# A change to a kernel

A Trainium2 kernel in Tile for eight cores. Each change is traced through the code before it is run; then its result is given, and at the end why.

## The inputs

From the reference program:

~~~python
D_MODEL = 1024
BATCH = 1
SEQ = 256
DEPTH = 1
MOBA_HEADS = 8
MOBA_HEAD_DIM = 64
MOBA_BLOCK = 256
MOBA_TOPK = 3
MOBA_Q_CHUNK = 64
RG_WIDTH = D_MODEL
RG_BLOCKS = 16
RG_BLOCK_DIM = RG_WIDTH // RG_BLOCKS
RG_CONV = 4
RG_C = 8.0
RG_A_MIN = 0.9
RG_A_MAX = 0.999
DIFF_HEADS = 4
DIFF_HEAD_DIM = 64
DIFF_Q_BLOCK = 128
D_FF = 2816
FFN_CONV = 3
N_BRANCHES = 3
RMS_EPS = 1e-6
MOBA_WIDTH = MOBA_HEADS * MOBA_HEAD_DIM
DIFF_QK_WIDTH = DIFF_HEADS * 2 * DIFF_HEAD_DIM
DIFF_V_WIDTH = DIFF_HEADS * 2 * DIFF_HEAD_DIM
IN_WIDTHS = (MOBA_WIDTH, MOBA_WIDTH, MOBA_WIDTH, DIFF_QK_WIDTH, DIFF_QK_WIDTH, DIFF_V_WIDTH, RG_WIDTH, RG_WIDTH, N_BRANCHES * D_MODEL)
IN_COLS = sum(IN_WIDTHS)
kernel_name = 'hybrid_moba_rglru_diffattn_convffn'
_first_inputs = setup_float32
_narrow_inputs = setup_float32
~~~

The reference program's inputs, by name, type and shape, before any split over the cores:

~~~text
x: bfloat16 [1, 256, 1024]
norm_mix_g: bfloat16 [1, 1024]
w_in: bfloat16 [1, 1024, 8192]
b_gate: bfloat16 [1, 3072]
rg_conv_w: bfloat16 [1, 4, 1024]
rg_conv_b: bfloat16 [1, 1024]
rg_w_a: bfloat16 [1, 16, 64, 64]
rg_b_a: bfloat16 [1, 1024]
rg_w_x: bfloat16 [1, 16, 64, 64]
rg_b_x: bfloat16 [1, 1024]
rg_lambda: bfloat16 [1, 1024]
diff_lq1: bfloat16 [1, 64]
diff_lk1: bfloat16 [1, 64]
diff_lq2: bfloat16 [1, 64]
diff_lk2: bfloat16 [1, 64]
diff_subln_g: bfloat16 [1, 128]
w_branch_a: bfloat16 [1, 512, 1024]
w_branch_b: bfloat16 [1, 1024, 1024]
w_branch_c: bfloat16 [1, 512, 1024]
w_out: bfloat16 [1, 1024, 1024]
norm_ffn_g: bfloat16 [1, 1024]
ffn_up: bfloat16 [1, 1024, 5632]
ffn_conv_w: bfloat16 [1, 3, 5632]
ffn_conv_b: bfloat16 [1, 5632]
ffn_down: bfloat16 [1, 2816, 1024]
final_norm_g: bfloat16 [1024]
~~~

## The kernel

This version passes the check below.

~~~python
import numpy as np
from concourse import mybir
import concourse.bass as bass
from concourse.replica_groups import get_cc_xor_peer_info
bf = mybir.dt.bfloat16
f32 = mybir.dt.float32
f32r = mybir.dt.float32r
ALU = mybir.AluOpType
AF = mybir.ActivationFunctionType
W8 = ("core_a", "core_b", "hbm")
GROUPS = [list(range(8))]
EPS = 1e-6
NEG = -1.0e30
LNEXP = "natural_log_exp_and_others"
GELU = "gelu_apprx_tanh_and_others"
def input_shard_spec():
    return {
        "rg_conv_w": (None, None, W8),
        "rg_conv_b": (None, W8),
        "rg_b_a": (None, W8),
        "rg_b_x": (None, W8),
        "rg_lambda": (None, W8),
        "rg_w_a": (None, W8, None, None),
        "rg_w_x": (None, W8, None, None),
        "w_branch_a": (None, None, W8),
        "w_branch_b": (None, None, W8),
        "w_branch_c": (None, None, W8),
        "w_out": (None, None, W8),
        "ffn_down": (None, W8, None),
    }
def kernel(tc, ins, outs):
    nc = tc.nc
    slopes = np.zeros((8, 128, 4), np.float32)
    for r in range(8):
        slopes[r, :, 0] = 2.0 ** -(r + 1)
        slopes[r, :, 1] = 2.0 ** (-2.0 * (r // 2 + 1))
        slopes[r, :, 2] = 1 - r % 2
        slopes[r, :, 3] = -(r % 2)
    t_slopes = nc.inline_tensor(slopes, name="c_slopes")
    gsum = np.kron(np.full((8, 8), 1.0 / 1024, np.float32), np.eye(16, dtype=np.float32))
    t_gsum = nc.inline_tensor(gsum, name="c_gsum")
    with tc.sbuf_pool(name="sb", bufs=1) as pool, tc.psum_pool(name="ps", bufs=1) as pp:
        with tc.manual_schedule():
            _body(tc, ins, outs[0], pool, pp, t_slopes, t_gsum)
def _body(tc, ins, out, pool, pp, t_slopes, t_gsum):
    nc = tc.nc
    V, A, P, T, S = nc.vector, nc.scalar, nc.gpsimd, nc.tensor, nc.sync
    cnt = [0]
    def sbt(shape, dt=f32, name=None):
        cnt[0] += 1
        return pool.tile(shape, dt, name=name or f"t{cnt[0]}")
    def ps(shape=(128, 512), dt=f32, tag="mm", bufs=4):
        cnt[0] += 1
        return pp.tile(list(shape), dt, name=f"p{cnt[0]}", tag=tag, bufs=bufs)
    def pq(shape=(128, 512), dt=f32):
        return ps(shape, dt, tag="pd")
    xt = sbt([128, 2, 1024], bf)
    xv = ins["x"][0].rearrange("(t p) d -> p t d", p=128)
    gmix = sbt([128, 8], bf)
    S.dma_start(out=xt[:, 0, :], in_=xv[:, 0, :])
    A.dma_start(out=gmix[:], in_=ins["norm_mix_g"][0].rearrange("(p k) -> p k", k=8))
    A.dma_start(out=xt[:, 1, :], in_=xv[:, 1, :])
    A.preload_act_table_set(LNEXP)
    pid = S.partition_id()
    head = S.snap(pid // 2)
    win = ins["w_in"][0].rearrange("(p k) n -> p k n", k=8)
    w_qk = sbt([128, 8, 128], bf)
    w_dqk = sbt([128, 8, 128], bf)
    w_v = sbt([128, 8, 192], bf)
    w_rx = sbt([128, 8, 128], bf)
    w_rg = sbt([128, 8, 128], bf)
    w_g = sbt([128, 3, 8, 128], bf)
    slp = sbt([128, 4], f32)
    vb = sbt([128, 8], bf)
    vb2 = sbt([128, 9], bf)
    wab = sbt([128, 2, 64], bf)
    xs = sbt([128, 2, 128], bf)
    fc = sbt([4, 704], bf)
    cw, cb = ins["ffn_conv_w"][0], ins["ffn_conv_b"]
    S.dma_start(out=w_rx[:], in_=win[:, :, bass.ds(pid * 128 + 3072, 128)])
    S.dma_start(out=wab[:, 0], in_=ins["rg_w_a"][0].rearrange("b p c -> (b p) c"))
    S.dma_start(out=wab[:, 1], in_=ins["rg_w_x"][0].rearrange("b p c -> (b p) c"))
    S.dma_start(out=w_dqk[:, :, 0:64], in_=win[:, :, bass.ds(pid * 64 + 1536, 64)])
    S.dma_start(out=w_dqk[:, :, 64:128], in_=win[:, :, bass.ds(pid * 64 + 2048, 64)])
    S.dma_start(out=w_qk[:, :, 0:64], in_=win[:, :, bass.ds(pid * 64, 64)])
    S.dma_start(out=w_qk[:, :, 64:128], in_=win[:, :, bass.ds(pid * 64 + 512, 64)])
    lqs = ("diff_lq1", "diff_lk1", "diff_lq2", "diff_lk2")
    def lq_load(i):
        S.dma_start(out=vb2[0:64, 4 + i:5 + i], in_=ins[lqs[i]].rearrange("o c -> c o"))
    S.dma_start(out=w_v[:, :, 0:64], in_=win[:, :, bass.ds(pid * 64 + 1024, 64)])
    S.dma_start(out=slp[:], in_=t_slopes[bass.ds(pid, 1), :, :].rearrange("o p c -> (o p) c"))
    lq_load(0)
    S.dma_start(out=w_v[:, :, 64:192], in_=win[:, :, bass.ds(head * 128 + 2560, 128)])
    for i in (1, 2, 3):
        lq_load(i)
    S.dma_start(out=w_rg[:], in_=win[:, :, bass.ds(pid * 128 + 4096, 128)])
    S.dma_start(out=vb2[:, 3:4], in_=ins["diff_subln_g"].rearrange("o c -> c o"))
    for i in range(3):
        S.dma_start(out=w_g[:, i], in_=win[:, :, bass.ds(pid * 128 + 5120 + i * 1024, 128)])
    S.dma_start(out=vb2[:, 0:3], in_=ins["b_gate"][0].rearrange("(i c) -> c i", i=3)[bass.ds(pid * 128, 128), :])
    w_ba = sbt([128, 4, 128], bf)
    S.dma_start(out=w_ba[:], in_=ins["w_branch_a"][0].rearrange("(p k) n -> p k n", k=4))
    w_bc = sbt([128, 4, 128], bf)
    w_bb = sbt([128, 8, 128], bf)
    blocks = [(0, 128), (128, 128), (256, 96), (352, 128), (480, 128), (608, 96)]
    w_o = sbt([128, 8, 128], bf)
    w_up = sbt([128, 8, 704], bf)
    upv = ins["ffn_up"][0].rearrange("(p k) n -> p k n", k=8)
    w_d = sbt([128, 3, 1024], bf)
    gs = sbt([128, 128], f32)
    gfin = sbt([128, 128], bf)
    zw = sbt([128, 512], bf)
    V.memset(zw[:], 0.0)
    epst = sbt([128, 1], f32)
    V.memset(epst[:], EPS)
    neghalf = sbt([128, 1], f32)
    V.memset(neghalf[:], -0.5)
    onesf = sbt([128, 128], f32)
    V.memset(onesf[:], 1.0)
    onesm = sbt([128, 1], bf)
    V.memset(onesm[:], 1.0 / 1024)
    onesd = sbt([128, 128], bf)
    V.memset(onesd[:], 1.0 / 128)
    rxp = sbt([128, 259], bf)
    V.memset(rxp[:, 0:3], 0.0)
    up = sbt([128, 6, 258], bf)
    V.memset(up[:, :, 0:2], 0.0)
    vpid = V.partition_id()
    vhalf = V.snap(vpid % 2)
    ident = sbt([128, 128], f32)
    P.memset(ident[:], 0.0)
    P.affine_select(out=ident[:], in_=ident[:], pattern=[[-1, 128]], compare_op=ALU.not_equal, fill=1.0, base=0, channel_multiplier=1)
    identb = sbt([128, 128], bf)
    P.tensor_copy(identb[:], ident[:])
    P.dma_start(out=vb[:, 7:8], in_=ins["rg_lambda"].rearrange("o c -> c o"))
    P.dma_start(out=vb[:, 0:4], in_=ins["rg_conv_w"][0].rearrange("j c -> c j"))
    P.dma_start(out=vb[:, 4:5], in_=ins["rg_conv_b"].rearrange("o c -> c o"))
    P.dma_start(out=vb[:, 5:6], in_=ins["rg_b_a"].rearrange("o c -> c o"))
    P.dma_start(out=vb[:, 6:7], in_=ins["rg_b_x"].rearrange("o c -> c o"))
    strip = sbt([128, 384], bf)
    P.iota(strip[:], [[1, 384]], base=-128, channel_multiplier=-1, allow_small_or_imprecise_dtypes=True)
    P.affine_select(out=strip[:], in_=strip[:], pattern=[[-1, 384]], compare_op=ALU.is_ge, fill=NEG, base=128, channel_multiplier=1)
    vc = sbt([128, 8], f32)
    sp = sbt([128, 7], f32)
    nb = sbt([128, 2], f32)
    P.tensor_scalar(sp[:, 1:2], vb[:, 7:8], 0.0, -2.0, ALU.max, ALU.mult)
    P.tensor_tensor(sp[:, 1:2], sp[:, 1:2], vb[:, 7:8], ALU.add)
    P.tensor_scalar(sp[:, 0:1], vb[:, 7:8], -1.0, 0.0, ALU.mult, ALU.max)
    wbd = sbt([128, 2, 128], bf)
    P.memset(wbd[:], 0.0)
    ppid = P.partition_id()
    sid = sbt([128, 2, 128], bf)
    E = sbt([128, 1024], bf)
    r_qk = sbt([128, 8, 128], f32r)
    r_dqk = sbt([128, 8, 128], f32r)
    hr = sbt([128, 8, 256], f32r)
    hb = sbt([128, 8, 256], bf)
    ya_all = sbt([128, 4, 256], bf)
    yb_all = [sbt([128, 8, 128], bf) for _ in range(2)]
    yc_all = sbt([128, 8, 128], bf)
    m_all = [sbt([128, 8, 128], bf) for _ in range(2)]
    x_all = [sbt([128, 8, 128], bf) for _ in range(2)]
    q_all = sbt([128, 256], f32r)
    P.memset(q_all[:].bitcast(f32), 0.0)
    ones8 = sbt([128, 128], f32r)
    V.tensor_copy(ones8[:], onesf[:])
    red = [sbt([128, 8, 128], bf) for _ in range(2)]
    f_all = [sbt([128, 8, 128], bf) for _ in range(2)]
    part = [sbt([128, 1024], bf) for _ in range(2)]
    o_in = sbt([128, 128], f32)
    with tc.collective(
        replica_groups=GROUPS,
        shared_outs=[ya_all[:], yc_all[:], q_all[:], o_in[:]] + [t[:] for t in yb_all + m_all + x_all + f_all + red],
        sems=14,
    ) as cc:
        P.tensor_copy(r_dqk[:], w_dqk[:])
        P.tensor_copy(vc[:, 4:5], vb[:, 4:5])
        P.tensor_scalar(nb[:], vb[:, 5:7], -1.0, None, ALU.mult)
        for b in range(2):
            P.tensor_copy(wbd[b * 64:(b + 1) * 64, :, b * 64:(b + 1) * 64], wab[b * 64:(b + 1) * 64])
        def warm(n, cols=512):
            for _ in range(n):
                w = ps()
                T.matmul(w[:, 0:cols], lhsT=zw[:, 0:128], rhs=zw[:, 0:cols], start=True, stop=True)
        warm(5)
        junk = sbt([128, 2, 1024], bf)
        ssq = sbt([128, 2], f32)
        A.activation(junk[:, 0], xt[:, 0], AF.Square, accum_out=ssq[:, 0:1])
        A.activation(junk[:, 1], xt[:, 1], AF.Square, accum_out=ssq[:, 1:2])
        xtv = xt[:].rearrange("s t (p k) -> s t k p", k=8)
        rst = sbt([128, 2], f32)
        A.activation(rst[:], ssq[:], AF.Ln, bias=epst[:], scale=1.0 / 1024)
        A.activation(rst[:], rst[:], AF.Exp, scale=-0.5)
        for t in range(2):
            for h in range(2):
                tp = pq((128, 4, 128), bf)
                for k in range(4):
                    T.transpose(tp[:, k, :], xtv[:, t, 4 * h + k, :], identb[:])
                ks = slice(4 * h, 4 * h + 4)
                V.tensor_tensor(hr[:, ks, t * 128:(t + 1) * 128], tp[:],
                                gmix[:, ks].unsqueeze(2).to_broadcast([128, 4, 128]), ALU.mult)
        warm(2)
        dr = sbt([128, 2, 128], f32)
        for t in range(2):
            A.activation(dr[:, t], ident[:], AF.Copy, scale=rst[:, t:t + 1])
        V.tensor_copy(hb[:, 0:5], hr[:, 0:5])
        A.copy(hb[:, 5:8], hr[:, 5:8])
        def proj(w, h):
            p = ps()
            for k in range(8):
                T.matmul(p[:, 0:256], lhsT=w[:, k, :], rhs=h[:, k, :], start=(k == 0), stop=(k == 7))
            return p
        dg = sbt([128, 4, 128], bf)
        V.tensor_tensor(dg[:], identb[:].unsqueeze(1).to_broadcast([128, 4, 128]),
                        vb[:, 0:4].unsqueeze(2).to_broadcast([128, 4, 128]), ALU.mult)
        p_rb = ps()
        for t in range(2):
            T.matmul(p_rb[:, t * 128:(t + 1) * 128], lhsT=onesf[:], rhs=dr[:, t], start=True, stop=True)
        rb = sbt([128, 256], f32)
        V.tensor_copy(rb[:], p_rb[:, 0:256])
        A.activation(sp[:, 1:2], sp[:, 1:2], AF.Exp)
        A.activation(sp[:, 3:4], sp[:, 1:2], AF.Ln, bias=1.0)
        p_rx = proj(w_rx, hb)
        V.tensor_tensor(rxp[:, 3:259], p_rx[:, 0:256], rb[:], ALU.mult)
        p_xr = pq()
        for j in range(4):
            T.matmul(p_xr[:, 0:256], lhsT=dg[:, j], rhs=rxp[:, j:j + 256], start=(j == 0), stop=(j == 3))
        xr = sbt([128, 256], bf)
        A.activation(xr[:], p_xr[:, 0:256], AF.Identity, bias=vc[:, 4:5])
        def part_proj(p, w, h, ks):
            for k in ks:
                T.matmul(p[:, 0:256], lhsT=w[:, k, :], rhs=h[:, k, :], start=(k == 0), stop=(k == 7))
        p_dqk = ps()
        p_ri = ps()
        part_proj(p_dqk, r_dqk, hr, range(6))
        T.matmul(p_ri[:, 0:256], lhsT=wbd[:, 0], rhs=xr[:], start=True, stop=True)
        T.matmul(p_ri[:, 256:512], lhsT=wbd[:, 1], rhs=xr[:], start=True, stop=True)
        part_proj(p_dqk, r_dqk, hr, range(6, 8))
        ri = sbt([128, 512], f32)
        A.activation(ri[:, 0:256], p_ri[:, 0:256], AF.Exp, bias=nb[:, 0:1], scale=-1.0)
        A.activation(ri[:, 256:512], p_ri[:, 256:512], AF.Exp, bias=nb[:, 1:2], scale=-1.0)
        P.tensor_scalar(sp[:, 2:3], sp[:, 1:2], 1.0, -1.0, ALU.add, ALU.add)
        P.tensor_tensor(sp[:, 2:3], sp[:, 1:2], sp[:, 2:3], ALU.subtract)
        P.tensor_tensor(sp[:, 3:4], sp[:, 2:3], sp[:, 3:4], ALU.add)
        P.tensor_tensor(sp[:, 3:4], sp[:, 0:1], sp[:, 3:4], ALU.add)
        P.tensor_scalar(sp[:, 4:5], sp[:, 3:4], -8.0, None, ALU.mult)
        for i in (1, 0):
            P.tensor_scalar(sid[:, i], identb[:], slp[:, i:i + 1], None, ALU.mult)
        lpr = sbt([64, 2], f32)
        P.tensor_tensor(lpr[:, 0:1], vb2[0:64, 4:5], vb2[0:64, 5:6], ALU.mult)
        P.tensor_tensor(lpr[:, 1:2], vb2[0:64, 6:7], vb2[0:64, 7:8], ALU.mult)
        P.tensor_copy(xs[:], xt[:, :, bass.ds(ppid * 128, 128)])
        for i in range(2):
            P.dma_start(out=fc[0:3, i * 352:(i + 1) * 352], in_=cw[:, bass.ds(ppid * 352 + i * 2816, 352)])
            P.dma_start(out=fc[3:4, i * 352:(i + 1) * 352], in_=cb[:, bass.ds(ppid * 352 + i * 2816, 352)])
        V.tensor_copy(r_qk[:], w_qk[:])
        def qk_evac(p):
            q = sbt([64, 256], f32r)
            k = sbt([64, 256], f32r)
            V.scalar_tensor_tensor(q[:], p[0:64, 0:256], 0.125, rb[0:64, :], ALU.mult, ALU.mult)
            V.tensor_tensor(k[:], p[64:128, 0:256], rb[64:128, :], ALU.mult)
            return q, k
        def scores(q, k, i):
            s0, s1 = pq(), pq()
            T.matmul(s0[:, 0:128], lhsT=sid[:, i], rhs=strip[:, 128:256], start=True, stop=False)
            T.matmul(s1[:, 0:256], lhsT=sid[:, i], rhs=strip[:, 0:256], start=True, stop=False)
            T.matmul(s0[:, 0:128], lhsT=q[:, 0:128], rhs=k[:, 0:128], start=False, stop=True)
            T.matmul(s1[:, 0:256], lhsT=q[:, 128:256], rhs=k[:], start=False, stop=True)
            return s0, s1
        def sm_max(s_):
            out_ = []
            for p, n in zip(s_, (128, 256)):
                nm = sbt([128, 1], f32)
                V.tensor_reduce(nm[:], p[:, 0:n], mybir.AxisListType.X, ALU.max, negate=True)
                out_.append(nm)
            return out_
        def sm_exp(s_, nm, l):
            es = []
            for t, n in enumerate((128, 256)):
                e = sbt([128, n], bf)
                A.activation(e[:], s_[t][:, 0:n], AF.Exp, bias=nm[t][:], accum_out=l[:, t:t + 1])
                es.append(e)
            return es
        def probs_tp(e):
            p = pq((128, 3, 128), bf)
            T.transpose(p[:, 0], e[0][:], identb[:])
            T.transpose(p[:, 1], e[1][:, 0:128], identb[:])
            T.transpose(p[:, 2], e[1][:, 128:256], identb[:])
            return p
        def probs_evac(p):
            t = sbt([128, 3, 128], bf)
            V.tensor_copy(t[:], p[:])
            return t
        def values(p, t, ks):
            for k in ks:
                T.matmul(p[:, 0:192], lhsT=hb[:, k, t * 128:(t + 1) * 128], rhs=w_v[:, k, :], start=(k == 0), stop=(k == 7))
        v0 = sbt([128, 192], bf)
        v1 = sbt([128, 192], bf)
        aa = sbt([128, 256], f32)
        a2 = sbt([128, 256], f32)
        bb = sbt([128, 256], f32)
        ix = sbt([128, 256], f32)
        le = sbt([128, 2], f32)
        lam = sbt([128, 1], f32)
        ld = sbt([128, 2], f32)
        lm = sbt([128, 2], f32)
        rld = sbt([128, 2], f32)
        rl = sbt([128, 2], f32)
        o_out = sbt([128, 2, 128], f32)
        rgn = sbt([128, 256], f32)
        gl = sbt([128, 256], f32)
        hh = sbt([128, 256], f32)
        ya = sbt([64, 256], bf)
        yb = [sbt([128, 128], bf) for _ in range(2)]
        halves = [slice(0, 128), slice(128, 256)]
        yc = sbt([128, 128], bf)
        oj = sbt([128, 129], f32)
        oj2 = sbt([128, 129], f32)
        V.memset(oj[:, 128:129], (128 * EPS) ** 0.5)
        on = sbt([128, 128], bf)
        oss = sbt([128, 1], f32)
        ors = sbt([128, 1], f32)
        g8 = sbt([128, 1], f32)
        tg = [sbt([128, 256], f32) for _ in range(3)]
        sm = cc.sems
        def send(i, dst, src, k=None):
            if k:
                cc.remote_dma_broadcast_einops(dst[:], src[:], remote_sem=sm[i], repeat="R (p k) f -> S (R p) k f", sizes={"k": k})
            else:
                cc.remote_dma_broadcast_einops(dst[:], src[:], remote_sem=sm[i], repeat="R p f -> S p R f")
        def recv(i, dst):
            cc.wait_inc(sm[i], 16, acquire=[dst[:]])
        def after(t, src):
            V.tensor_copy(t, src)
        dqT, dkT = qk_evac(p_dqk)
        p_qk = proj(r_qk, hr)
        dps = scores(dqT, dkT, 1)
        V.tensor_scalar(ri[:], ri[:], 1.0e38, 1.0, ALU.min, ALU.add)
        A.activation(ri[:], ri[:], AF.Ln)
        A.activation(ri[:, 0:256], ri[:, 0:256], AF.Exp, scale=-1.0)
        A.activation(aa[:], ri[:, 0:256], AF.Exp, scale=sp[:, 4:5])
        qT, kT = qk_evac(p_qk)
        nmd = sm_max(dps)
        p_l = ps()
        T.matmul(p_l[:, 0:2], lhsT=onesf[0:64, :], rhs=lpr[:], start=True, stop=True)
        pv0 = ps()
        values(pv0, 0, range(8))
        d = sm_exp(dps, nmd, ld)
        A.activation(le[:], p_l[:, 0:2], AF.Exp)
        A.activation(ri[:, 256:512], ri[:, 256:512], AF.Exp, scale=-1.0)
        P.tensor_tensor(ix[:], ri[:, 256:512], xr[:], ALU.mult)
        V.scalar_tensor_tensor(a2[:], aa[:], -1.0, aa[:], ALU.mult, ALU.mult)
        V.tensor_scalar(a2[:], a2[:], 1.0, 1.0e-30, ALU.add, ALU.max)
        A.activation(v0[:], pv0[:, 0:192], AF.Copy, scale=rst[:, 0:1])
        aps = scores(qT, kT, 0)
        nmm = sm_max(aps)
        pv1 = ps()
        values(pv1, 1, range(4))
        dtp = probs_tp(d)
        values(pv1, 1, range(4, 8))
        A.activation(a2[:], a2[:], AF.Ln)
        A.activation(a2[:], a2[:], AF.Exp, scale=0.5)
        e = sm_exp(aps, nmm, lm)
        A.preload_act_table_set(GELU)
        dpt = probs_evac(dtp)
        P.tensor_tensor(bb[:], a2[:], ix[:], ALU.mult)
        V.tensor_scalar(v1[:], pv1[:, 0:192], rst[:, 1:2], None, ALU.mult)
        V.scalar_tensor_tensor(lam[:], le[:, 0:1], 0.2, le[:, 1:2], ALU.add, ALU.subtract)
        V.reciprocal(rld[:], ld[:])
        V.tensor_scalar(lam[:], lam[:], slp[:, 3:4], slp[:, 2:3], ALU.mult, ALU.add)
        V.tensor_scalar(rld[:], rld[:], lam[:], None, ALU.mult)
        p_rg = ps()
        part_proj(p_rg, w_rg, hb, range(6))
        p_o = pq((128, 2, 128))
        T.matmul(p_o[:, 0], lhsT=dpt[:, 0], rhs=v0[:, 64:192], start=True, stop=True)
        T.matmul(p_o[:, 1], lhsT=dpt[:, 1], rhs=v0[:, 64:192], start=True, stop=False)
        T.matmul(p_o[:, 1], lhsT=dpt[:, 2], rhs=v1[:, 64:192], start=False, stop=True)
        part_proj(p_rg, w_rg, hb, range(6, 8))
        after(w_bc[0:1, 0:1, 0:1], rld[0:1, 0:1].unsqueeze(1))
        S.dma_start(out=w_bc[:], in_=ins["w_branch_c"][0].rearrange("(h p) n -> p h n", p=128))
        for t in range(2):
            V.tensor_scalar(o_out[:, t], p_o[:, t], rld[:, t:t + 1], None, ALU.mult)
        S.dma_start(out=w_bb[:], in_=ins["w_branch_b"][0].rearrange("(p k) n -> p k n", k=8))
        for arm in tc.SwitchCoreId([mybir.EngineType.Pool], n=128):
            to = get_cc_xor_peer_info(arm.logical, 1)
            cc.remote_dma(o_in[:], o_out[:, 1 - arm.logical % 2, :], remote_sem=cc.sems[12], pid=to.peer_pid,
                          routing_id=to.peer_routing_id, dma_engine_mask=to.peer_dma_mask)
        cc.wait_inc(cc.sems[12], 16, acquire=[o_in[:]])
        V.tensor_tensor(rgn[:], p_rg[:, 0:256], rb[:], ALU.mult)
        V.reciprocal(rl[:], lm[:])
        P.tensor_scalar(e[0][:], e[0][:], rl[:, 0:1], None, ALU.mult)
        V.tensor_tensor_scan(hh[:], aa[:], bb[:], 0.0, ALU.mult, ALU.add)
        def gate_mm(p, i, ks):
            for k in ks:
                T.matmul(p[:, 0:256], lhsT=w_g[:, i, k, :], rhs=hb[:, k, :], start=(k == 0), stop=(k == 7))
        def gate(p, i):
            V.tensor_tensor(tg[i][:], p[:, 0:256], rb[:], ALU.mult)
            A.activation(tg[i][:], tg[i][:], AF.Tanh, bias=hbg[:, i:i + 1], scale=0.5)
        pg0, pg1, pg2 = ps(), ps(), ps()
        gate_mm(pg0, 0, range(8))
        gate_mm(pg1, 1, range(8))
        A.activation(gl[:], rgn[:], AF.Gelu_apprx_tanh)
        A.activation(e[1][:], e[1][:], AF.Copy, scale=rl[:, 1:2])
        for t in range(2):
            V.tensor_tensor(yb[t][:], hh[:, halves[t]], gl[:, halves[t]], ALU.mult)
            send((2, 13)[t], yb_all[t], yb[t], 8)
        gate_mm(pg2, 2, range(2))
        etp = probs_tp(e)
        V.tensor_tensor(oj[:, 0:128], o_out[:, bass.ds(vhalf, 1), :].rearrange("p o f -> p (o f)"), o_in[:], ALU.add)
        A.activation(oj2[:], oj[:], AF.Square, scale=128 ** -0.5, accum_out=oss[:])
        P.tensor_tensor(ors[:], oss[:], neghalf[:], ALU.pow)
        pt = probs_evac(etp)
        gate_mm(pg2, 2, range(2, 6))
        hbg = sbt([128, 4], f32)
        V.tensor_scalar(hbg[:, 0:3], vb2[:, 0:3], 0.5, None, ALU.mult)
        p_ya = ps()
        T.matmul(p_ya[0:64, 0:128], lhsT=v0[:, 0:64], rhs=pt[:, 0], start=True, stop=True)
        T.matmul(p_ya[0:64, 128:256], lhsT=v0[:, 0:64], rhs=pt[:, 1], start=True, stop=False)
        T.matmul(p_ya[0:64, 128:256], lhsT=v1[:, 0:64], rhs=pt[:, 2], start=False, stop=True)
        gate_mm(pg2, 2, range(6, 8))
        A.copy(ya[:], p_ya[0:64, 0:256])
        send(0, ya_all, ya, 4)
        V.tensor_scalar(g8[:], vb2[:, 3:4], 0.8, None, ALU.mult)
        V.tensor_scalar(on[:], oj[:, 0:128], ors[:], None, ALU.mult)
        otp = pq((128, 128), bf)
        T.transpose(otp[:], on[:], identb[:])
        gate(pg1, 1)
        V.tensor_scalar(yc[:], otp[:], g8[:], None, ALU.mult)
        send(1, yc_all, yc)
        after(w_o[0:1, 0:1, 0:1], g8[0:1, 0:1].unsqueeze(1))
        gate(pg0, 0)
        gate(pg2, 2)
        P.memset(E[:], 0.0)
        P.tensor_copy(E[:, bass.ds(ppid * 128, 128)], ident[:])
        def up_load(g, k, n=4):
            S.dma_start(out=w_up[:, k:k + n, g * 352:(g + 1) * 352],
                        in_=upv[:, k:k + n, bass.ds(pid * 352 + g * 2816, 352)])
        S.dma_start(out=w_o[:], in_=ins["w_out"][0].rearrange("(p k) n -> p k n", k=8))
        S.dma_start(out=vb2[:, 8:9], in_=ins["norm_ffn_g"].rearrange("o c -> c o")[bass.ds(pid * 128, 128), :])
        up_load(0, 0)
        A.preload_act_table_set(LNEXP)
        halves = [slice(0, 128), slice(128, 256)]
        zb = [ps(), ps()]
        for t in range(2):
            recv((2, 13)[t], yb_all[t])
            for k in range(8):
                T.matmul(zb[t][:, 0:128], lhsT=w_bb[:, k], rhs=yb_all[t][:, k], start=(k == 0), stop=(k == 7))
        recv(0, ya_all)
        za = [pq(), pq()]
        for t in range(2):
            for k in range(4):
                T.matmul(za[t][:, 0:128], lhsT=w_ba[:, k], rhs=ya_all[:, k, halves[t]], start=(k == 0), stop=(k == 3))
        recv(1, yc_all)
        ycv = yc_all[:].rearrange("p (h b) f -> p h b f", b=2)
        zc = [pq(), pq()]
        for t in range(2):
            for r in range(4):
                T.matmul(zc[t][:, 0:128], lhsT=w_bc[:, r], rhs=ycv[:, r, t], start=(r == 0), stop=(r == 3))
        prods = [[sbt([128, 128], f32) for _ in range(3)] for _ in range(2)]
        mms = [sbt([128, 128], bf) for _ in range(2)]
        def mulz(i, z, t):
            V.scalar_tensor_tensor(prods[t][i][:], tg[i][:, halves[t]], 1.0, z[t][:, 0:128], ALU.add, ALU.mult)
        def add01(E_, t):
            E_.tensor_tensor(prods[t][1][:], prods[t][0][:], prods[t][1][:], ALU.add)
        def fin(t):
            V.tensor_tensor(mms[t][:], prods[t][1][:], prods[t][2][:], ALU.add)
            send(3 + t, m_all[t], mms[t], 8)
        mulz(1, zb, 0)
        mulz(1, zb, 1)
        mulz(0, za, 0)
        mulz(0, za, 1)
        add01(V, 0)
        mulz(2, zc, 0)
        fin(0)
        add01(V, 1)
        mulz(2, zc, 1)
        fin(1)
        after(w_up[0:1, 4:5, 0:1], mms[1][0:1, 0:1].unsqueeze(1))
        up_load(0, 4)
        V.tensor_scalar(hbg[:, 3:4], vb2[:, 8:9], 0.5, None, ALU.mult)
        g2 = sbt([128, 1], f32)
        V.tensor_copy(g2[:], vb2[:, 8:9])
        xsT = sbt([128, 256], f32)
        xsg = sbt([128, 256], f32)
        xtp = pq((128, 256), bf)
        for t in range(2):
            T.transpose(xtp[:, t * 128:(t + 1) * 128], xs[:, t], identb[:])
        A.copy(xsT[:], xtp[:])
        A.activation(xsg[:], xsT[:], AF.Copy, scale=g2[:])
        fvp = ps((128, 6, 4), bf)
        for i, (o, n) in enumerate(blocks):
            T.transpose(fvp[0:n, i, :], fc[:, o:o + n], identb[0:4, 0:4])
        fv = sbt([128, 6, 4], f32)
        V.memset(fv[:], 0.0)
        fvb = fvp[:].rearrange("p (g i) c -> p g i c", g=2)
        fvs = fv[:].rearrange("p (g i) c -> p g i c", g=2)
        V.tensor_copy(fvs[:, :, 0:2], fvb[:, :, 0:2])
        V.tensor_copy(fvs[0:96, :, 2], fvb[0:96, :, 2])
        warm(6)
        sq = sbt([128, 256], bf)
        x1 = sbt([128, 256], bf)
        for t in range(2):
            recv(3 + t, m_all[t])
            px = ps()
            for k in range(8):
                T.matmul(px[:, 0:128], lhsT=w_o[:, k], rhs=m_all[t][:, k], start=(k == 0), stop=(k == 7))
            xg = sbt([128, 128], bf)
            V.scalar_tensor_tensor(xg[:], px[:, 0:128], hbg[:, 3:4], xsg[:, halves[t]], ALU.mult, ALU.add)
            send(5 + t, x_all[t], xg, 8)
            if t == 1:
                P.tensor_copy(w_up[0:1, 0:1, 352:353], xg[0:1, 0:1].unsqueeze(1))
                up_load(1, 0, 2)
            V.scalar_tensor_tensor(x1[:, halves[t]], px[:, 0:128], 0.5, xsT[:, halves[t]], ALU.mult, ALU.add)
            A.activation(sq[:, halves[t]], x1[:, halves[t]], AF.Square)
        pds = [pq() for _ in range(4)]
        psst = ps()
        parts = [(0, 0, 512, pds[0][:], A), (0, 512, 512, pds[1][:], V),
                 (1, 512, 512, pds[2][:], V), (1, 0, 256, pds[3][:, 0:256], A), (1, 256, 256, psst[:, 256:512], A)]
        def resid(ps_):
            for t, c, n, p, _ in ps_:
                T.matmul(p, lhsT=x1[:, halves[t]], rhs=E[:, c:c + n], start=True, stop=False)
        resid(parts[0:3])
        pq1 = ps()
        T.matmul(pq1[0:1, 0:256], lhsT=onesm[:], rhs=sq[:], start=True, stop=True)
        resid(parts[3:4])
        qrow = sbt([1, 256], f32r)
        after(w_up[0:1, 2:3, 352:353], pq1[0:1, 0:1].unsqueeze(1))
        up_load(1, 2, 2)
        up_load(1, 4)
        V.tensor_copy(qrow[:], pq1[0:1, 0:256])
        cc.remote_dma_broadcast_einops(q_all[0:8, :], qrow[:], remote_sem=sm[7], repeat="R p f -> S (R p) f")
        S.dma_start(out=w_d[:, 0:2, :], in_=ins["ffn_down"][0, 0:256, :].rearrange("(i p) n -> p i n", p=128))
        S.dma_start(out=w_d[0:96, 2, :], in_=ins["ffn_down"][0, 256:352, :])
        S.dma_start(out=gs[:], in_=t_gsum[:, :])
        S.dma_start(out=gfin[:], in_=ins["final_norm_g"][:].rearrange("(c f) -> c f", c=8).unsqueeze(1).to_broadcast([8, 16, 128]))
        fd = sbt([128, 3, 3, 128], bf)
        for i in range(3):
            for j in range(3):
                V.tensor_scalar(fd[:, i, j], identb[:], fv[:, 3 + i, j:j + 1], None, ALU.mult)
        rbf = sbt([128, 256], f32)
        def upmm(ii, pu, ts=(0, 1), ks=range(8)):
            o, n = blocks[ii]
            for t in ts:
                for k in ks:
                    T.matmul(pu[0:n, halves[t]], lhsT=w_up[:, k, o:o + n], rhs=x_all[t][:, k], start=(k == 0), stop=(k == 7))
        def evac(ii, pu):
            n = blocks[ii][1]
            V.tensor_tensor(up[0:n, ii, 2:258], pu[0:n, 0:256], rbf[0:n, :], ALU.mult)
        pgs = [ps(), ps(), ps()]
        pug = [p[:, 0:256] for p in pgs]
        pss = psst[:, 0:256]
        recv(5, x_all[0])
        for i in range(3):
            upmm(i, pug[i], (0,))
        recv(6, x_all[1])
        upmm(0, pug[0], (1,), range(4))
        recv(7, q_all)
        T.matmul(pss, lhsT=ones8[:], rhs=q_all[:], start=True, stop=True)
        A.activation(rbf[:], pss, AF.Ln, bias=epst[:])
        A.activation(rbf[:], rbf[:], AF.Exp, scale=-0.5)
        A.preload_act_table_set(GELU)
        upmm(0, pug[0], (1,), range(4, 8))
        for i in (1, 2):
            upmm(i, pug[i], (1,))
        puv = []
        for i in range(3):
            pu = pss if i == 0 else ps()
            upmm(3 + i, pu)
            puv.append(pu)
        tt = [sbt([128, 256], f32) for _ in range(3)]
        uu = [sbt([128, 256], f32) for _ in range(3)]
        gg = [sbt([128, 256], bf) for _ in range(3)]
        def g1(i):
            n = blocks[i][1]
            V.tensor_scalar(tt[i][0:n], up[0:n, i, 0:256], fv[0:n, i, 0:1], None, ALU.mult)
        def g2c(i):
            n = blocks[i][1]
            V.scalar_tensor_tensor(uu[i][0:n], up[0:n, i, 1:257], fv[0:n, i, 1:2], tt[i][0:n], ALU.mult, ALU.add)
        t3 = sbt([128, 256], f32)
        def taps(i):
            n = blocks[i][1]
            for j, d in ((0, tt[i]), (1, uu[i]), (2, t3)):
                A.activation(d[0:n], up[0:n, i, j:j + 256], AF.Copy, scale=fv[0:n, i, j:j + 1])
            P.tensor_tensor(tt[i][0:n], tt[i][0:n], uu[i][0:n], ALU.add)
            P.tensor_tensor(tt[i][0:n], tt[i][0:n], t3[0:n], ALU.add)
        def gl(i):
            n = blocks[i][1]
            A.activation(gg[i][0:n], tt[i][0:n], AF.Gelu_apprx_tanh, bias=fv[0:n, i, 3:4])
        def g3(i):
            n = blocks[i][1]
            V.scalar_tensor_tensor(tt[i][0:n], up[0:n, i, 2:258], fv[0:n, i, 2:3], uu[i][0:n], ALU.mult, ALU.add)
            A.activation(gg[i][0:n], tt[i][0:n], AF.Gelu_apprx_tanh, bias=fv[0:n, i, 3:4])
        def g1a(i):
            n = blocks[i][1]
            A.activation(tt[i][0:n], up[0:n, i, 0:256], AF.Copy, scale=fv[0:n, i, 0:1])
        evac(0, pug[0])
        evac(1, pug[1])
        g1(0)
        evac(2, pug[2])
        g1a(1)
        taps(2)
        g2c(0)
        evac(3, puv[0])
        g3(0)
        g2c(1)
        evac(4, puv[1])
        g3(1)
        gl(2)
        evac(5, puv[2])
        act = []
        def conv(i):
            n = blocks[i][1]
            pc = ps()
            for j in range(3):
                T.matmul(pc[0:n, 0:256], lhsT=fd[0:n, i, j, 0:n], rhs=up[0:n, 3 + i, j:j + 256], start=(j == 0), stop=(j == 2))
            return pc
        def glu(i, pc):
            n = blocks[i][1]
            av = sbt([128, 256], bf)
            V.scalar_tensor_tensor(av[0:n], pc[0:n, 0:256], fv[0:n, 3 + i, 3:4], gg[i][0:n], ALU.add, ALU.mult)
            act.append(av)
        pcs = [conv(i) for i in range(3)]
        for i in range(3):
            glu(i, pcs[i])
        def down(j, i):
            t, c, m, p, _ = parts[j]
            n = blocks[i][1]
            T.matmul(p, lhsT=act[i][0:n, halves[t]], rhs=w_d[0:n, i, c:c + m], start=False, stop=(i == 2))
        def out_part(j):
            t, c, m, p, eng = parts[j]
            if eng is A:
                A.copy(part[t][:, c:c + m], p)
            else:
                V.tensor_copy(part[t][:, c:c + m], p)
        def scatter(t):
            cc.remote_dma_broadcast_einops(
                red[t][:], part[t][:], remote_sem=sm[8 + t], rearrange="R (S q) (c f) -> S (c q) R f", sizes={"c": 8})
        for i in range(3):
            down(0, i)
            down(1, i)
        out_part(0)
        A.preload_act_table_set("sqrt_and_others")
        out_part(1)
        scatter(0)
        for j in (2, 3, 4):
            if j == 4:
                resid(parts[4:])
            for i in range(3):
                down(j, i)
            out_part(j)
        scatter(1)
        gsr = sbt([128, 128], f32r)
        V.tensor_copy(gsr[:], gs[:])
        warm(2)
        fss = [sbt([128, 1], f32r) for _ in range(2)]
        frs = [sbt([128, 1], f32) for _ in range(2)]
        fj = sbt([128, 128], f32)
        fos = [sbt([128, 128], bf) for _ in range(2)]
        prs = [ps(), ps()]
        xns = [sbt([128, 128], f32) for _ in range(2)]
        pfs = [ps(), ps()]
        def sums(t, rs):
            for r in rs:
                T.matmul(prs[t][:, 0:128], lhsT=identb[:], rhs=red[t][:, r], start=(r == 0), stop=(r == 7))
        def squares(t):
            with nc.allow_low_precision(reason="accumulates in float32, stored as the float32r matmul operand"):
                A.activation(fj[:], prs[t][:, 0:128], AF.Square, accum_out=fss[t][:, 0:1])
        def finish(t):
            A.activation(frs[t][:], pfs[t][:, 0:1], AF.Sqrt, bias=epst[:])
            V.tensor_tensor(xns[t][:], prs[t][:, 0:128], gfin[:], ALU.mult)
            V.reciprocal(frs[t][:], frs[t][:])
            V.tensor_scalar(fos[t][:], xns[t][:], frs[t][:], None, ALU.mult)
        def total(t):
            T.matmul(pfs[t][:, 0:1], lhsT=gsr[:], rhs=fss[t][:], start=True, stop=True)
        cc.wait_inc(sm[8], 16, acquire=[red[0][:]])
        sums(0, range(8))
        squares(0)
        total(0)
        finish(0)
        cc.wait_inc(sm[9], 16, acquire=[red[1][:]])
        sums(1, range(8))
        squares(1)
        total(1)
        finish(1)
        for arm in tc.SwitchCoreId([mybir.EngineType.Pool, mybir.EngineType.SP], n=128):
            r = arm.logical % 8
            to = get_cc_xor_peer_info(arm.logical, r)
            masks = [get_cc_xor_peer_info(arm.logical - r + q, q).peer_dma_mask for q in range(8)]
            arrivals = sum(bin(m).count("1") for m in masks)
            for t in range(2):
                pieces = [([bass.Src(fos[t][c * 16:(c + 1) * 16, :])],
                           [bass.Dst(f_all[t][r * 16:(r + 1) * 16, c, :], rid=to.peer_routing_id, pnc=to.peer_pid, write_sem=sm[10 + t].sem)])
                          for c in range(8)]
                cc.remote_dma_fused([bass.RemoteDMATransfer(dma_engine_mask=to.peer_dma_mask, pieces=pieces)])
            if r == 0:
                for t in range(2):
                    cc.wait_inc(sm[10 + t], arrivals, acquire=[f_all[t][:]])
                    S.dma_start(out=out[0, t * 128:(t + 1) * 128, :], in_=f_all[t][:].rearrange("p c f -> p (c f)"))
~~~

## The check

Each version is built for the chip and then run in the instruction-level simulator with its race detector on. The run must end, and the outputs must be finite and agree with the reference within bounds. A version can fail by a data race, a semaphore race, a deadlock, NaN or inf, wrong values, a read of memory that it has not written, or a refusal by the build. The simulator fills memory that was never written with NaN and refuses most reads of bytes that still belong to an earlier tile. Tile gives a tile its slot at its first write; tiles of one tag take their slots in the order in which the code first writes them, while other ready work may be reordered; a deadlock over slots is found when the kernel is built.

## Change 1, to the kernel above

~~~diff
--- before.py
+++ after.py
@@ -161,9 +161,7 @@
     m_all = [sbt([128, 8, 128], bf) for _ in range(2)]
     x_all = [sbt([128, 8, 128], bf) for _ in range(2)]
     q_all = sbt([128, 256], f32r)
-    P.memset(q_all[:].bitcast(f32), 0.0)
     ones8 = sbt([128, 128], f32r)
-    V.tensor_copy(ones8[:], onesf[:])
     red = [sbt([128, 8, 128], bf) for _ in range(2)]
     f_all = [sbt([128, 8, 128], bf) for _ in range(2)]
     part = [sbt([128, 1024], bf) for _ in range(2)]
@@ -389,6 +387,7 @@
         V.tensor_tensor(rgn[:], p_rg[:, 0:256], rb[:], ALU.mult)
         V.reciprocal(rl[:], lm[:])
         P.tensor_scalar(e[0][:], e[0][:], rl[:, 0:1], None, ALU.mult)
+        P.memset(q_all[:].bitcast(f32), 0.0)
         V.tensor_tensor_scan(hh[:], aa[:], bb[:], 0.0, ALU.mult, ALU.add)
         def gate_mm(p, i, ks):
             for k in ks:
@@ -432,6 +431,7 @@
         gate(pg2, 2)
         P.memset(E[:], 0.0)
         P.tensor_copy(E[:, bass.ds(ppid * 128, 128)], ident[:])
+        P.tensor_copy(ones8[:], onesf[:])
         def up_load(g, k, n=4):
             S.dma_start(out=w_up[:, k:k + n, g * 352:(g + 1) * 352],
                         in_=upv[:, k:k + n, bass.ds(pid * 352 + g * 2816, 352)])
@@ -524,7 +524,7 @@
         T.matmul(pq1[0:1, 0:256], lhsT=onesm[:], rhs=sq[:], start=True, stop=True)
         resid(parts[3:4])
         qrow = sbt([1, 256], f32r)
-        after(w_up[0:1, 2:3, 352:353], pq1[0:1, 0:1].unsqueeze(1))
+        P.tensor_copy(w_up[0:1, 2:3, 352:353], sq[0:1, 128:129].unsqueeze(1))
         up_load(1, 2, 2)
         up_load(1, 4)
         V.tensor_copy(qrow[:], pq1[0:1, 0:256])
@@ -553,13 +553,13 @@
         for i in range(3):
             upmm(i, pug[i], (0,))
         recv(6, x_all[1])
-        upmm(0, pug[0], (1,), range(4))
+        upmm(0, pug[0], (1,), range(5))
         recv(7, q_all)
         T.matmul(pss, lhsT=ones8[:], rhs=q_all[:], start=True, stop=True)
         A.activation(rbf[:], pss, AF.Ln, bias=epst[:])
         A.activation(rbf[:], rbf[:], AF.Exp, scale=-0.5)
         A.preload_act_table_set(GELU)
-        upmm(0, pug[0], (1,), range(4, 8))
+        upmm(0, pug[0], (1,), range(5, 8))
         for i in (1, 2):
             upmm(i, pug[i], (1,))
         puv = []
~~~

### Trace

1. Hunks in order.
 - Hunk 1 drops `P.memset(q_all...)` and `V.tensor_copy(ones8[:], onesf[:])` from before the collective.
 - Hunk 2 puts the `q_all` memset inside the collective, on Pool after `P.tensor_scalar(e[0][:]...)`.
 - Hunk 3 fills `ones8` on Pool after the `E` copy.
 - Hunk 4 replaces the gate write to `w_up[0:1, 2:3, 352:353]`: Pool from `sq[0:1, 128:129]`, instead of Vector from `pq1`.
 - Hunk 5 moves the split of `upmm(0, pug[0], (1,), ...)` from 4 to 5.
 - No pool tag, tile, semaphore or size changes.

2. `q_all` contents. The reader is `T.matmul(pss, lhsT=ones8[:], rhs=q_all[:]...)`, behind `recv(7, q_all)`, over 128 partitions. Peers write rows 0 to 7 by `remote_dma_broadcast_einops(q_all[0:8, :], qrow[:], ...)`. Rows 8 to 127 come only from the memset, which still covers all 128x256 values and precedes the matmul in the code. The operand is unchanged: SBUF, f32 view, on Pool. No NaN remains if the memset lands first.

3. Could the late memset wipe, or race with, a peer's row? `q_all` is in `shared_outs`, so entry to the collective no longer covers the zeroing. The order must come from data. A peer's `qrow` comes from `pq1`, from `sq`, from `x1`, from `px`, from `recv(3 + t, m_all[t])`, which needs this core's `send(3 + t, ...)`. Its `mms` needs `prods[t][2]`, hence `zc`, hence `recv(1, yc_all)`, which takes every core's `yc`.

4. On this core, `yc` comes from `otp`, from `on`, which reads `ors`, written by `P.tensor_tensor(ors[:], oss[:], neghalf[:], ALU.pow)`. That Pool instruction stands after the memset. The Trainium skill's GPSIMD page warns that consecutive Pool instructions are no barrier between Q7 cores, so issue order alone is not enough. But it also says that each core starts N+1 only after its own share of N, and that an instruction completes when all eight cores are done with their writes landed. `ors` spans 128 partitions, so all eight cores pass their memset share before `ors` can complete. Vector's read of `ors` waits for that completion.

5. So the chain is memset, `ors`, `on`, `yc`, `send(1, ...)`, each peer's `zc`, `m`, `sq`, `qrow`, then the remote write. It holds for core 0, a middle core and core 7 alike, since the y and m broadcasts go to all cores. The core's own row is sent later still. How the collective checks a local write to a shared output before its acquire is not in the printed lines; that is a residual doubt.

6. Does the memset wait on anything that closes a cycle? It has no input. Before it Pool waits for `rl` (from `lm`) and `e[0]`, and for the earlier peer exchange in `o_in`, as it already did. No new wait arises.

7. `ones8`: Pool copies f32 SBUF to f32r SBUF. Pool already writes f32r in `P.tensor_copy(r_dqk[:], w_dqk[:])`. `onesf` is written by `V.memset(onesf[:], 1.0)` before the collective. The only reader is the `pss` matmul, far below, so first write precedes first read. Its Pool neighbours, the `E` copy and the later sends, share no bytes with it.

8. The gate: `sq` is SBUF bf16, so Pool may read it; `pq1` in PSUM would have been barred. Source and target are both [1,1,1]. Element 128 belongs to `halves[1]`, written by `A.activation(sq[:, halves[t]]...)` at t=1, before this line. `up_load(1, 2, 2)` writes k 2 to 3, columns 352 to 703, covering the gate byte afterwards; write-after-write orders the two. `up_load(0, 0)` stops at column 351, so it is untouched. Both accesses to `sq`, Pool and the `pq1` matmul, are reads.

9. Could that copy hang Pool? It waits for Square at t=1, which needs `px` at t=1, which needs `recv(4)`. The sends feeding that receive are earlier in Pool's order. The `q_all` broadcast follows it and itself depends on `sq` through `pq1`. No cycle.

10. The split: k runs 0..4, then 5..7; start at k=0, stop at k=7, each k once. The intervening `pss` matmul writes `psst[:, 0:256]`, a different tile and bank from `pgs[0]`, so its bit clearing cannot touch the open group. Both `recv(6, x_all[1])` and `up_load(0, 4)` precede k=4.

11. Weighing: no fault was found. The riskiest new access is the `q_all` memset inside the collective; `P.tensor_tensor(ors[:], ...)` feeding `yc` closes it. Should that be judged unordered, the failure would be a data race. A pass is expected.

Verdict before the run: it passes the check (chance of passing: 80 in 100).

### Result

The version passed the check.

## Why change 1 passed

A near version failed with a data race:

~~~text
concourse.bass_interp.WorkerRaceCondition: Worker process crashed during simulation: 1 (exit code 1), 2 (exit code 1), 3 (exit code 1), 4 (exit code 1), 5 (exit code 1), 6 (exit code 1), 7 (exit code 1), 8 (exit code 1)
Worker 1 raised bass_rust.RaceCondition: Multi-core race on t52_210: prior op issued by core 0, current op issued by core 5 (detected on core 0)
WRITE(t52_210) without proper synchronization with prior op WRITE(t52_210) which is core 0 Pool instruction #45, but this WRITE is only synchronized with core 0 Pool instructions through #43.
[cut]
~~~

From that version to this one:

~~~diff
--- before.py
+++ after.py
@@ -388,4 +388,5 @@
         V.reciprocal(rl[:], lm[:])
         P.tensor_scalar(e[0][:], e[0][:], rl[:, 0:1], None, ALU.mult)
+        P.memset(q_all[:].bitcast(f32), 0.0)
         V.tensor_tensor_scan(hh[:], aa[:], bb[:], 0.0, ALU.mult, ALU.add)
         def gate_mm(p, i, ks):
@@ -431,5 +432,4 @@
         P.memset(E[:], 0.0)
         P.tensor_copy(E[:, bass.ds(ppid * 128, 128)], ident[:])
-        P.memset(q_all[:].bitcast(f32), 0.0)
         P.tensor_copy(ones8[:], onesf[:])
         def up_load(g, k, n=4):
@@ -525,5 +525,5 @@
         resid(parts[3:4])
         qrow = sbt([1, 256], f32r)
-        after(w_up[0:1, 2:3, 352:353], pq1[0:1, 0:1].unsqueeze(1))
+        P.tensor_copy(w_up[0:1, 2:3, 352:353], sq[0:1, 128:129].unsqueeze(1))
         up_load(1, 2, 2)
         up_load(1, 4)
@@ -554,5 +554,5 @@
             upmm(i, pug[i], (0,))
         recv(6, x_all[1])
-        upmm(0, pug[0], (1,), range(4))
+        upmm(0, pug[0], (1,), range(5))
         recv(7, q_all)
         T.matmul(pss, lhsT=ones8[:], rhs=q_all[:], start=True, stop=True)
@@ -560,5 +560,5 @@
         A.activation(rbf[:], rbf[:], AF.Exp, scale=-0.5)
         A.preload_act_table_set(GELU)
-        upmm(0, pug[0], (1,), range(4, 8))
+        upmm(0, pug[0], (1,), range(5, 8))
         for i in (1, 2):
             upmm(i, pug[i], (1,))
~~~

The place most easily broken is the order between this core's zeroing of `q_all` and the peers' writes into `q_all[0:8, :]`. The memset now sits inside the collective, so data must order it.

It stands ahead of `P.tensor_tensor(ors[:], oss[:], neghalf[:], ALU.pow)` on Pool. Vector waits for `ors` to make `on`, which leads to `yc` and `send(1, yc_all, yc)`. Every peer's `zc`, `mms`, `px`, `sq` and `qrow` lie behind that `yc`. Hence each remote write follows completion of `ors`, and so of the earlier memset: both operands start at partition 0, and by the GPSIMD page each Q7 core takes its share of an instruction after finishing the previous one.

The near version put the memset after the copy into `E`, behind `ors` and `send(1, ...)`. Nothing the peers wait for shows its completion; the later m sends only follow it in Pool issue order. The message matches: write by core 5 against Pool instruction #45, synchronized only through #43. `q_all` is the 52nd `sbt` call, so `t52_210` is `q_all`. In the near version the only Pool compute instruction that writes it is that memset, so #45 is the memset, #44 is the copy into `E`, and #43 is `P.memset(E[:], 0.0)`, which that copy must wait for. The other lines that differ, the gate and the split, do not write `q_all`. The message shows that completion and not issue must be ordered: the m sends are issued after #45, yet the write counts as synchronized only through #43.

The trace in hindsight. The forecast was right. Step 4 decided it, with step 3's chain: `ors` completes after the memset and gates `yc`.

Step 6 is right that Pool waits for `rl` and `e[0]`, but false in "and for the earlier peer exchange in `o_in`": `cc.wait_inc` executes nothing by default and holds later accesses to `o_in`, of which the memset is none. The send reads `o_out`; the first reader of `o_in` is Vector's `oj` add, and Pool meets that only through `ors`, after the memset. The conclusion of no cycle still stands.

Step 5 left open how a local write to a shared output before its acquire is checked; that rests on lines not printed. The pass settles that this one is accepted by the simulator; chip not run.

To carry over. When a local clear of a shared output moves inside a collective, find a compute instruction later on the same engine whose completion, not issue, every peer's write depends on, and check that the clear stands before it.
